# A change to a kernel

A Trainium2 kernel in raw Bass. Each change is traced through the code before it is run; then its result is given, and at the end why.

## The inputs

From the reference program:

~~~python
D_MODEL = 1024
BATCH = 1
SEQ = 256
DEPTH = 2
GRID_W = 64
CTX_LEN = 256
HEAD_DIM = 64
A_HEADS = 8
A_KV_HEADS = 2
A_GROUP = A_HEADS // A_KV_HEADS
B_HEADS = 4
C_GROUPS = 4
C_GROUP_DIM = 64
C_WIDTH = C_GROUPS * C_GROUP_DIM
POOL_WINDOWS = (2, 4, 8, 16)
NA_WIN_ROWS = 8
NA_WIN_COLS = 16
Q_BLOCK = 128
ROPE_THETA = 10000.0
AXIS_ROPE_DIM = HEAD_DIM // 2
N_BRANCHES = 3
D_FF = 2816
N_EXPERTS = 8
TOP_K = 2
D_FF_EXPERT = 3584
N_DENSE_LAYERS = (DEPTH + 1) // 2
N_MOE_LAYERS = DEPTH // 2
EPS = 1e-6
A_Q = A_HEADS * HEAD_DIM
A_KV = A_KV_HEADS * HEAD_DIM
B_W = B_HEADS * HEAD_DIM
IN_SPLITS = (A_Q, A_KV, A_KV, B_W, B_W, B_W, C_WIDTH, N_BRANCHES * D_MODEL)
IN_COLS = sum(IN_SPLITS)
kernel_name = "hybrid_parallel_gqa_natten_pool_moe_diffusion"
_drawn_inputs = setup_inputs
def setup_inputs(seed: int = 0) -> dict:
    key = jax.random.key(seed)
    ks = jax.random.split(key, 32)
    f32 = jnp.float32
    D = D_MODEL
    def nrm(k, shape, scale):
        return jax.random.normal(k, shape, f32) * scale
    return {
        "x": nrm(ks[0], (BATCH, SEQ, D), 1.0),
        "c": nrm(ks[1], (BATCH, D), 1.0),
        "ctx": nrm(ks[2], (BATCH, CTX_LEN, D), 1.0),
        "c_ctx": nrm(ks[3], (D,), 1.0),
        "w_mod": nrm(ks[4], (DEPTH, D, 6 * D), 0.5 * D ** -0.5),
        "b_mod": nrm(ks[5], (DEPTH, 6 * D), 0.02),
        "norm1_g": 1.0 + nrm(ks[6], (DEPTH, D), 0.02),
        "norm2_g": 1.0 + nrm(ks[7], (DEPTH, D), 0.02),
        "w_in": nrm(ks[8], (DEPTH, D, IN_COLS), D ** -0.5),
        "q_norm_g": 1.0 + nrm(ks[9], (DEPTH, HEAD_DIM), 0.02),
        "k_norm_g": 1.0 + nrm(ks[10], (DEPTH, HEAD_DIM), 0.02),
        "na_rel_bias": nrm(ks[11], (DEPTH, B_HEADS, 2 * NA_WIN_ROWS - 1, 2 * NA_WIN_COLS - 1), 0.5),
        "pool_w": nrm(ks[12], (DEPTH, C_GROUPS, C_GROUP_DIM, C_GROUP_DIM), C_GROUP_DIM ** -0.5),
        "pool_scale": 1.0 + nrm(ks[13], (DEPTH, C_WIDTH), 0.1),
        "w_branch_a": nrm(ks[14], (DEPTH, A_Q, D), A_Q ** -0.5),
        "w_branch_b": nrm(ks[15], (DEPTH, B_W, D), B_W ** -0.5),
        "w_branch_c": nrm(ks[16], (DEPTH, C_WIDTH, D), C_WIDTH ** -0.5),
        "w_out": nrm(ks[17], (DEPTH, D, D), D ** -0.5),
        "ffn_w1": nrm(ks[18], (N_DENSE_LAYERS, D, D_FF), D ** -0.5),
        "ffn_w3": nrm(ks[19], (N_DENSE_LAYERS, D, D_FF), D ** -0.5),
        "ffn_w2": nrm(ks[20], (N_DENSE_LAYERS, D_FF, D), D_FF ** -0.5),
        "router_w": nrm(ks[21], (N_MOE_LAYERS, D, N_EXPERTS), D ** -0.5),
        "router_b": nrm(ks[22], (N_MOE_LAYERS, N_EXPERTS), 0.01),
        "moe_w1": nrm(ks[23], (N_MOE_LAYERS, N_EXPERTS, D, D_FF_EXPERT), D ** -0.5),
        "moe_w3": nrm(ks[24], (N_MOE_LAYERS, N_EXPERTS, D, D_FF_EXPERT), D ** -0.5),
        "moe_w2": nrm(ks[25], (N_MOE_LAYERS, N_EXPERTS, D_FF_EXPERT, D), D_FF_EXPERT ** -0.5),
        "final_g": 1.0 + nrm(ks[26], (D,), 0.02),
    }
def setup_inputs(seed=0):
    import zlib
    import numpy as np
    out = dict(_drawn_inputs(seed))
    spreads = {}
    factors = {'norm1_g': 7.039,
     'norm2_g': 3.814,
     'q_norm_g': 8.0,
     'k_norm_g': 8.0,
     'na_rel_bias': 5.724,
     'router_b': 4.63,
     'final_g': 2.79}
    for name, (base, spread) in spreads.items():
        noise = np.random.default_rng([zlib.crc32(name.encode()), seed]).standard_normal(out[name].shape)
        drawn = base * np.exp(spread * noise) if base else spread * noise
        out[name] = __import__('jax').numpy.asarray(drawn.astype(out[name].dtype))
    for name, factor in factors.items():
        out[name] = (out[name] * factor).astype(out[name].dtype)
    return out
~~~

## The kernel

This version passes the check below. Parts that the changes do not touch are left out, as marked.

~~~python
from contextlib import ExitStack
import numpy as np
import concourse.bass as bass
from concourse import mybir
F32 = mybir.dt.float32
F32R = mybir.dt.float32r
I32 = mybir.dt.int32
ALU = mybir.AluOpType
ACT = mybir.ActivationFunctionType
AX = mybir.AxisListType.X
P = 128
D = 1024
DC = D // P
S = 256
T = 2 * S
CTX, LAT = 0, 1
DEPTH = 2
HD = 64
GRID_W = 64
KEY_TILES = T // P
# ... lines 21 to 25 left out
GROUPS = F_EXPERT // 256
SLOTS = 96
PASSES = -(-S // SLOTS)
# ... lines 29 to 35 left out
MASKED = -1e30
# ... lines 37 to 43 stand in the diff
VEC_COLS = {}
# ... lines 45 to 47 left out
        VEC_COLS[_name, _l] = (_at, _at + _n)
        _at += _n
for _name, _n in (("final", DC), ("cond", 2 * DC), ("rw", DC * N_EXPERTS), ("rb", N_EXPERTS)):
    VEC_COLS[_name] = (_at, _at + _n)
    _at += _n
# ... lines 53 to 80 stand in the diff
            slabs.append(("in", layer, s))
# ... lines 82 to 84 left out
        fills.extend(("in", layer, n) for n in [("bk", 0), ("bk", 1)])
        fills.extend(("qkb", layer, j) for j in range(5))
# ... lines 87 to 100 stand in the diff
            slabs.extend(("in", layer, W_IN_GATE + 4 * b + j) for b in range(3))
            fills.extend(("gate", layer, j, b, m) for b in range(3) for m in range(2))
            slabs.append(("proj", layer, j))
            fills.extend(("proj", layer, j, b, m) for b in range(3) for m in range(2))
        for j in range(4):
            slabs.append(("out", layer, j))
# ... lines 107 to 126 stand in the diff
    return {k: n for n, k in enumerate(slabs)}, {k: n for n, k in enumerate(fills)}
# ... lines 128 to 130 left out
SHARED.sort(key=SPLITS.get)
# ... lines 132 to 138 stand in the diff
            b, j = divmod(s - W_IN_GATE, 4)
# ... lines 140 to 148 left out
EXPERT_SLABS = []
# ... lines 150 to 159 left out
STREAM = []
# ... lines 161 to 168 left out
def build(nc, a):
    with ExitStack() as ctx:
        base = -(-nc.sbuf_base // 32) * 32
        def at(name, kb, shape, dt=F32):
            return nc.alloc_sbuf_tensor_at(name, shape, dt, offset=base + -(-int(kb * 1024) // 32) * 32)
# ... lines 174 to 180 left out
        Y = at("Y", 56, [P, DC, T])
        QK = at("QK", 72, [P, 5, T])
        BQ = at("BQ", 82, [P, 2, T])
        BK = at("BK", 86, [P, 2, T])
        V = at("V", 90, [P, KEY_TILES, 384])
# ... lines 186 to 195 left out
        H = at("H", 132, [P, DC, T])
# ... lines 197 to 203 stand in the diff
        TMP = at("TMP", 184, [P, 2, T])
# ... lines 205 to 207 left out
        CONST = at("CONST", 189, [P, N_CONST])
# ... lines 209 to 215 stand in the diff
            small[name] = at(f"s_{name}", kb, [P, n])
# ... lines 217 to 244 left out
        def const(name, p0=0, p1=P):
            lo, hi = CONST_COLS[name]
            return CONST[p0:p1, lo:hi]
# ... lines 248 to 250 left out
        ident, ones, eps = const("ident"), const("ones"), const("eps")
        MOD = [small["mod0"], small["mod1"]]
# ... lines 253 to 256 left out
        turned = [psum(f"turned{i}", [P, 512]) for i in range(2)]
        pv_bank = psum("pv_bank", [P, 512])
        consts_in, vecs_in, x_in, pool_in = sem("consts_in"), sem("vecs_in"), sem("x_in"), sem("pool_in")
# ... lines 260 to 268 left out
        L = range(DEPTH)
# ... lines 270 to 285 left out
        turned_out_act = [sem(f"turned_out_act{l}") for l in L]
        turned_out_dve = [sem(f"turned_out_dve{l}") for l in L]
        pv_full = [sem(f"pv_full{l}") for l in L]
        y_ready = [sem(f"y_ready{l}") for l in L]
# ... lines 290 to 303 left out
        def acc(key):
            return bank[FILLS[key] % BANKS]
        def wait_full(eng, key):
            n = FILLS[key]
            eng.wait_ge(full[n % BANKS], n // BANKS + 1)
        def wait_taken(eng, key):
            n = FILLS[key]
            eng.wait_ge(free[n % BANKS], n // BANKS + 1)
        def freed(key):
            return free[FILLS[key] % BANKS]
# ... lines 314 to 372 left out
        def _(sp):
# ... lines 374 to 416 left out
            def wait_split(k, i):
                sp.wait_ge(moe_lo_dve, i * N_EXPERT_SLABS + k + 1)
                sp.wait_ge(moe_lo_pool, i * N_EXPERT_SLABS + k + 1)
# ... lines 420 to 423 left out
            def stream_load(k):
                kind, n = STREAM[k][:2]
                src, row = (a["moe_up"], (2 * n + STREAM[k][2]) * P) if kind == "up" else (a["moe_w2"], n * P)
                sp.dma_start(moe_slab[k % MOE_RING][:].rearrange("p k n -> p (k n)"), src[row:row + P, :])\
                    .then_inc(moe_in[k % MOE_RING], 16)
# ... lines 429 to 435 stand in the diff
                sp.wait_ge(moe_lo_dve, k - MOE_RING + 1)
                sp.wait_ge(moe_lo_pool, k - MOE_RING + 1)
# ... lines 438 to 441 left out
            overflow_steps(sp, overflow, lambda: [sp.sem_inc(s, 16 * ROUNDS) for s in moe_in])
            for c in range(0, DC, 2):
                sp.wait_ge(out_ready, c + 2)
                sp.dma_start(a["out"][:, S * c:S * (c + 2)], OUT[:, c:c + 2, :].rearrange("p k n -> p (k n)"))\
                    .then_inc(out_done, 16)
            sp.wait_ge(out_done, 16 * DC // 2)
# ... lines 448 to 503 left out
        def _(pe):
            def fill(key):
                n = FILLS[key]
                if n >= BANKS:
                    pe.wait_ge(free[n % BANKS], n // BANKS)
                return bank[n % BANKS]
            def filled(ins, key):
                ins.then_inc(full[FILLS[key] % BANKS], 1)
            def slab(key):
                if is_split(key):
                    wait_parts(pe, key)
                    return w_hi[SPLITS[key] % 2], w_lo[SPLITS[key] % 2]
                n = SLABS[key]
                pe.wait_ge(slab_in[n % RING], 16 * (n // RING + 1))
                return (ring[n % RING],)
# ... lines 519 to 532 left out
            def chain(out, pairs):
                last = len(pairs) - 1
# ... lines 535 to 554 stand in the diff
                pe.wait_ge(sq_summed[key], DC - 1)
# ... lines 556 to 560 left out
                for t in range(tiles):
# ... lines 562 to 569 stand in the diff
                ALL = slice(None)
# ... lines 571 to 623 left out
            def qk_bcast(layer):
                tq = 4 if layer == 0 else 2
                for j in range(5):
# ... lines 627 to 629 left out
                    for t in range(tq if j < 4 else 4):
                        col = 2 * (j * tq + t)
# ... lines 632 to 636 left out
            def rope(layer):
                for j in range(5):
                    out = fill(("rope", layer, j))
                    wait_taken(pe, ("qkb", layer, j))
# ... lines 641 to 677 stand in the diff
                        pe.wait_ge(turned_out_dve[layer], u)
                    tiles = 4 if stream == LAT else 2
                    for t in range(tiles):
                        b, n = divmod(t, tiles // 2)
                        for qt in range(2):
# ... lines 683 to 713 stand in the diff
# ... lines 714 to 731 left out
            def merge(layer):
                lo, hi = x_range(layer)
                nq = hi - lo
                for j in range(4):
                    for b in range(3):
                        w = slab(("in", layer, W_IN_GATE + 4 * b + j))
                        for m in range(2):
                            key = ("gate", layer, j, b, m)
                            out = fill(key)
                            filled(split_chain(out[:, 0:nq], [
                                ([t[:, k, P * m:P * m + P] for t in w], [t[:, k, lo:hi] for t in (H_HI, H_LO)])
# ... lines 743 to 749 stand in the diff
# ... lines 750 to 754 left out
            def out_proj(layer):
                nq = S * len(streams_of(layer))
                wait_taken(pe, ("proj", layer, 3, 2, 1))
                for j in range(4):
                    (w,) = slab(("out", layer, j))
                    for m in range(2):
                        key = ("out", layer, j, m)
                        out = fill(key)
# ... lines 763 to 769 stand in the diff
                        for name in ("w1", "w3"):
                            w = slab((name, part, s))
                            for m in range(2):
                                key = (name, part, s, m)
                                out = fill(key)
                                for k in range(DC):
                                    if part == 0 and s == 0 and name == "w1" and m == 0:
                                        pe.wait_ge(h_lo_ready[0, 2], k + 1)
# ... lines 778 to 785 stand in the diff
                        w = [t[:].rearrange("p k n -> p (k n)")[:, 0:n * 256].rearrange("p (k n) -> p k n", k=n)
                             for t in slab(("w2", part, j))]
                        for m in range(2):
                            key = ("down", part, j, m)
                            out = fill(key)
# ... lines 791 to 798 stand in the diff
# ... lines 799 to 805 left out
                for i in range(4):
                    out = fill(("turn", i))
                    t, half = divmod(i, 2)
# ... lines 809 to 898 left out
            def expert(e, i, again):
# ... lines 900 to 917 left out
                for n in range(4):
# ... lines 919 to 924 left out
# ... lines 925 to 932 stand in the diff
# ... lines 933 to 942 left out
            for i in range(4):
                wait_taken(pe, ("turn", i))
# ... lines 945 to 964 left out
        def _(act):
# ... lines 966 to 1013 left out
            def in_proj(layer):
# ... lines 1015 to 1036 left out
                af(small["qks"][:, 0:cols], acc(("qkstat", layer))[:, 0:cols], ACT.Sqrt, scale=1.0 / HD, bias=eps)\
                    .then_inc(freed(("qkstat", layer)), 1)
                for m in range(2):
                    key = ("in", layer, ("bk", m))
                    wait_full(act, key)
                    af(BK[:, m, :], acc(key)[:], ACT.Copy).then_inc(freed(key), 1)
                high_part()
                for m in range(2):
                    key = ("in", layer, ("bv", m))
                    wait_full(act, key)
                    af(V[:, 2 * m:2 * m + 2, P:384], acc(key)[:].rearrange("p (t n) -> p t n", t=2), ACT.Copy)\
                        .then_inc(freed(key), 1)
                for m in (range(2) if layer == 0 else (1,)):
                    key = ("in", layer, ("u", m))
                    wait_full(act, key)
# ... lines 1052 to 1060 stand in the diff
                    for t in range(2):
                        col = 2 * u + t
                        if stream == LAT:
                            key = ("score", layer, u, t)
                            src, n = acc(key)[:], T
                        else:
                            key = ("score", layer, u, 0)
                            src, n = acc(key)[:, S * t:S * t + S], S
                        ins = af(PR[:, u % 2, t, 0:n], src, ACT.Exp, bias=small["nm"][:, col:col + 1],
                                 accum_out=small["rs"][:, col:col + 1])
# ... lines 1071 to 1101 stand in the diff
                    key = ("pool", layer, p)
                    wait_full(act, key)
                    af(DT[:, p, 0:nq], acc(key)[:, 0:nq], ACT.Copy).then_inc(freed(key), 1)
                for p in range(2):
# ... lines 1106 to 1108 left out
                    af(Y[:, 6 + p, 0:nq], acc(key)[:, 0:nq], ACT.Copy, scale=VEC[:, lo:lo + 1])\
                        .then_inc(freed(key), 1)
# ... lines 1111 to 1268 left out
        def _(dve):
            v = nc.vector
            seq = [0]
            def link(ins):
# ... lines 1273 to 1292 stand in the diff
                lo = VEC_COLS[f"g{w}", layer][0]
                g = VEC[:, lo:lo + DC].unsqueeze(2).to_broadcast([P, DC, 2])
                v.scalar_tensor_tensor(
                    small[f"scale{w}"][:].rearrange("p (a b) -> p a b", b=2),
                    MOD[layer][:, 16 * part:16 * part + 16].rearrange("p (a b) -> p a b", b=2),
                    1.0, g, ALU.add, ALU.mult).then_inc(scale_ready, 1)
            def norm(key, lo, hi):
                tiles = (hi - lo) // P
                n = FILLS["stat", key]
                dve.wait_ge(free[n % BANKS], n // BANKS + 1)
# ... lines 1303 to 1320 stand in the diff
                if c > 1:
# ... lines 1322 to 1324 left out
            def residuals(layer, part, keys, norm_key):
                for c, key in enumerate(keys):
# ... lines 1327 to 1334 stand in the diff
                lo, hi = x_range(layer)
                for j in range(5):
# ... lines 1337 to 1339 left out
                    v.tensor_copy(QK[:, j, 0:n], acc(key)[:, 0:n]).then_inc(freed(key), 1)
                    if layer == 1 and j % 2:
                        low_half(2 + j // 2)
                for m in range(2):
                    key = ("in", layer, ("av", m))
                    wait_full(dve, key)
                    v.tensor_copy(V[:, 2 * m:2 * m + 2, 0:P],
                                  acc(key)[:].rearrange("p (t n) -> p t n", t=2)[:, :, P:2 * P])\
                        .then_inc(freed(key), 1)
# ... lines 1349 to 1357 left out
                    v.tensor_tensor(view, view, const("wmask").unsqueeze(1).to_broadcast([P, 16, GRID_W]), ALU.add)\
                        .then_inc(bias_ready[layer], 1)
            def qk_norm(layer):
# ... lines 1361 to 1369 left out
                for j in range(5):
# ... lines 1371 to 1374 left out
                    v.scalar_tensor_tensor(QK[:, j, 0:n], QK[:, j, 0:n], gain, acc(key)[:, 0:n], ALU.mult, ALU.mult)\
                        .then_inc(freed(key), 1)
                if layer == 1:
                    low_half(6)
                for j in range(5):
# ... lines 1380 to 1383 left out
                    v.tensor_tensor(small["t1"][:], acc(key)[:, 0:S], const("sin"), ALU.mult).then_inc(freed(key), 1)
# ... lines 1385 to 1387 left out
                    v.tensor_tensor(x, x, small["t1"][:], ALU.add).then_inc(qk_ready[layer], 1)
                    dve.wait_ge(qk_ready[layer], j + 1)
# ... lines 1390 to 1396 stand in the diff
                            key = ("score", layer, u, t)
# ... lines 1398 to 1404 stand in the diff
                                wait_full(dve, key)
                            src = acc(key)[:, S * t:S * t + S]
                        ins = v.reduce_max(small["mx"][:, col:col + 1], src, AX)
                    link(ins)
# ... lines 1409 to 1415 stand in the diff
                    n = T if stream == LAT else S
                    for t in range(2):
                        p = PR[:, u % 2, t, 0:n]
# ... lines 1419 to 1440 stand in the diff
                if layer == 1:
# ... lines 1442 to 1460 left out
            def residual(layer, part, key, c):
# ... lines 1462 to 1467 left out
                ins.then_inc(freed(key), 1)
            def feed_forward():
                q = 0
                for part, n in enumerate(PART_CHUNKS):
                    for s in range(n // 2):
                        for m in range(2):
# ... lines 1474 to 1477 left out
                                dve.wait_ge(hid_lo_ready, q - 3)
# ... lines 1479 to 1486 stand in the diff
                rb = vec("rb").unsqueeze(1).to_broadcast([P, 2, 8])
                lg = R1
                link(v.tensor_tensor(lg[:], acc(("logit",))[:, 0:16].rearrange("p (t e) -> p t e", t=2), rb, ALU.add))
                dve.sem_inc(freed(("logit",)), 1)
# ... lines 1491 to 1592 left out
            def expert(e, i, again):
# ... lines 1594 to 1614 left out
# ... lines 1615 to 1628 stand in the diff
# ... lines 1629 to 1657 left out
def constants():
    c = np.zeros((P, N_CONST), np.float32)
    def put(name, value):
        lo, hi = CONST_COLS[name]
        c[:, lo:hi] = value
# ... lines 1663 to 1678 left out
    col = p % GRID_W
# ... lines 1680 to 1682 left out
    put("iota", np.arange(PASSES * SLOTS))
# ... lines 1684 to 1689 stand in the diff
            lo, hi = max(out - w // 2, 0), min(out - w // 2 + w, S)
# ... lines 1691 to 1694 left out
def slabs(w):
# ... lines 1696 to 1707 left out
    cols = (heads[:, None] * HD + np.arange(HD)).reshape(-1)
# ... lines 1709 to 1716 left out
    for part, n in enumerate(PART_CHUNKS):
# ... lines 1718 to 1726 left out
    def put(name, value):
        lo, hi = VEC_COLS[name]
        vecs[:, lo:hi] = value
# ... lines 1730 to 1766 left out
~~~

## The check

Each version is built for the chip and then run in the instruction-level simulator with its race detector on. The run must end, and the outputs must be finite and agree with the reference within bounds. A version can fail by a data race, a semaphore race, a deadlock, NaN or inf, wrong values, a read of memory that it has not written, or a refusal by the build. The simulator fills memory that was never written with NaN and refuses most reads of bytes that still belong to an earlier tile. The race detector takes semaphore waits and drains, with what follows from them, as order. Queue order serves between TensorE's matmuls and transposes, except in the row-tile case below; on another engine it does not order a compute instruction's write after an earlier compute instruction's read, whatever the distance. It also counts as data races, when nothing orders them, two engines on one PSUM bank and 32-partition quadrant, reads included; two matmuls from different row tiles of one tiling mode into one bank and quadrant; and two Pool instructions in which different Q7 cores both read or both write the same 16 partitions, the cores being counted from each operand's start partition. A wait on an engine's compute instruction covers its earlier compute instructions. Most reads of SBUF or PSUM bytes last written under another tensor's name are refused, padding included.

## Change 1, to the kernel above

~~~diff
--- before.py
+++ after.py
@@ -37,7 +37,7 @@
 CONST_COLS = {}
 _at = 0
 for _name, _n in (("ident", P), ("ones", P), ("perm", P), ("before", P), ("blk2", 2), ("cos", S), ("sin", S),
-                  ("wmask", GRID_W), ("iota", PASSES * SLOTS), ("lower", 64), ("eps", 1)):
+                  ("wmask", GRID_W), ("iota", PASSES * SLOTS), ("lower", 64), ("eps", 1), ("fold", 4)):
     CONST_COLS[_name] = (_at, _at + _n)
     _at += _n
 N_CONST = _at
@@ -53,28 +53,37 @@
 N_VEC = _at
 W_IN_Q = (0, 1)
 W_IN_KV, W_IN_BQ, W_IN_BK, W_IN_BV, W_IN_U, W_IN_GATE = 2, 3, 4, 5, 6, 7
-MOD_AT_START, MOD_IN_ATTENTION, MOD_IN_FFN = range(8), range(8, 32), range(34, 42)
-MOD_IN_NORM = {(0, 1): (), (0, 2): (32, 33), (1, 1): (42, 43), (1, 2): (44, 45, 46, 47)}
+MOD_PAIRS = 24
+MOD_AT_START = range(4)
+def attention_pairs(layer):
+    streams = (LAT, CTX) if layer == 0 else (LAT,)
+    return [(b, j, s) for b, n in (("A", 4), ("B", 2)) for j in range(n) for s in streams]
 def attention_units(layer):
-    streams = (LAT, CTX) if layer == 0 else (LAT,)
-    return [(b, h, s) for b, n in (("A", 8), ("B", 4)) for s in streams for h in range(n)]
+    return [(b, j, g, s) for b, j, s in attention_pairs(layer) for g in range(2)]
+MOD_IN_ATTENTION = (range(4, 16), range(16, 22))
+MOD_IN_NORM = (22, 23)
 def is_split(slab):
     return slab[0] in ("in", "w1", "w3", "w2")
 def schedule():
     slabs, fills = [], []
-    def mod(n):
-        slabs.append(("mod", n))
-        fills.append(("mod", n))
-        if n % 4 == 3:
-            fills.append(("turned_mod", n // 4))
+    def mod(i):
+        slabs.extend([("mod", 2 * i), ("mod", 2 * i + 1)])
+        fills.append(("mod", i))
+    def turned_mod(g):
+        fills.append(("turned_mod", g))
     def norm(key):
         fills.extend([("stat", key), ("bcast", key)])
         if key == (0, 2):
             slabs.extend([("w1", 0, 0), ("w3", 0, 0)])
-        for n in MOD_IN_NORM[key]:
-            mod(n)
-    for n in MOD_AT_START:
-        mod(n)
+        if key == (1, 2):
+            for i in MOD_IN_NORM:
+                mod(i)
+            turned_mod(11)
+    for i in MOD_AT_START:
+        mod(i)
+        if i == 2:
+            turned_mod(0)
+    turned_mod(1)
     for layer in range(DEPTH):
         norm((layer, 1))
         for s in range(7):
@@ -87,14 +96,19 @@
         fills.extend(("in", layer, n) for n in [("bv", 0), ("bv", 1)])
         fills.extend(("rope", layer, j) for j in range(5))
         fills.extend(("in", layer, ("u", m)) for m in range(layer, 2))
-        units = attention_units(layer)
-        for u in range(2):
-            fills.extend(("score", layer, u, q) for q in range(2 if units[u][2] == LAT else 1))
-        for u in range(len(units)):
-            if u + 2 < len(units):
-                fills.extend(("score", layer, u + 2, q) for q in range(2 if units[u + 2][2] == LAT else 1))
-            if layer == 0:
-                mod(MOD_IN_ATTENTION[u])
+        pairs = attention_pairs(layer)
+        def scores(p, t):
+            if p < len(pairs) and (pairs[p][2] == LAT or t == 0):
+                fills.extend(("score", layer, 2 * p + g, t) for g in range(2))
+        scores(0, 0)
+        scores(0, 1)
+        for p in range(len(pairs)):
+            scores(p + 1, 0)
+            if p and p % 2 == 0:
+                turned_mod(MOD_IN_ATTENTION[layer][p - 1] // 2)
+            mod(MOD_IN_ATTENTION[layer][p])
+            scores(p + 1, 1)
+        turned_mod(MOD_IN_ATTENTION[layer][-1] // 2)
         fills.extend(("pool", layer, p) for p in range(2))
         fills.extend(("poolw", layer, p) for p in range(2))
         for j in range(4):
@@ -107,20 +121,14 @@
             fills.extend(("out", layer, j, m) for m in range(2))
         norm((layer, 2))
         if layer == 0:
-            later = list(MOD_IN_FFN)
             for part, n in enumerate(PART_CHUNKS):
                 for s in range(n // 2):
                     if (part, s) != (0, 0):
                         slabs.extend([("w1", part, s), ("w3", part, s)])
                     fills.extend([("w1", part, s, 0), ("w1", part, s, 1), ("w3", part, s, 0), ("w3", part, s, 1)])
-                    if later:
-                        mod(later.pop(0))
                 for j in range(4):
                     slabs.append(("w2", part, j))
                     fills.extend(("down", part, j, m) for m in range(2))
-                    if later:
-                        mod(later.pop(0))
-            assert not later
     fills.append(("logit",))
     fills.extend(("turn", i) for i in range(4))
     fills.append(("prefix",))
@@ -132,7 +140,7 @@
 def last_fill(slab):
     kind = slab[0]
     if kind == "mod":
-        return slab
+        return ("mod", slab[1] // 2)
     if kind == "in":
         _, layer, s = slab
         if s >= W_IN_GATE:
@@ -197,7 +205,7 @@
         BIAS = at("BIAS", 148, [P, 2, 4, S])
         POOL = at("POOL", 156, [P, 2, 4, S])
         PR = at("PR", 164, [P, 2, 2, T])
-        PT = at("PT", 172, [P, 2, 4, S])
+        PT = at("PT", 172, [P, 4, 4, S])
         QK_SQ = at("QK_SQ", 164, [P, 5, T])
         SQ_SUM = at("SQ_SUM", 176, [P, T])
         SQ = at("SQ", 180, [P, 2, T])
@@ -209,7 +217,7 @@
         VEC = at("VEC", 195, [P, N_VEC])
         kb = 195 + N_VEC * 4 / 1024
         small = {}
-        for name, n in (("cond", 32 * DC), ("modrow", 256), ("mod0", 96), ("mod1", 96), ("scale1", 2 * DC), ("scale2", 2 * DC),
+        for name, n in (("cond", 32 * DC), ("modrow", 1024), ("mod0", 96), ("mod1", 96), ("scale1", 2 * DC), ("scale2", 2 * DC),
                         ("rms", 4), ("rrms", 4), ("qks", 40), ("qkr", 40), ("gq8", 1),
                         ("mx", 48), ("nm", 48), ("rs", 48), ("ri", 48), ("t1", S)):
             kb = -(-kb * 1024 // 32) * 32 / 1024
@@ -429,7 +437,7 @@
             wait_full(sp, ("out", 1, 3, 1))
             for k in range(RING, MOE_RING):
                 stream_load(k)
-            wait_full(sp, ("mod", 47))
+            wait_full(sp, ("mod", MOD_PAIRS - 1))
             for k in range(RING):
                 stream_load(k)
             for k in range(MOE_RING, len(STREAM)):
@@ -535,20 +543,25 @@
                 for k, (lhs, rhs) in enumerate(pairs):
                     ins = mm(out, lhs, rhs, start=k == 0, stop=k == last)
                 return ins
-            def mod(n):
-                (w,), out, q = slab(("mod", n)), fill(("mod", n)), n % 4
-                filled(chain(out[32 * q:32 * q + 32, 0:256],
-                             [(small["cond"][:, 32 * k:32 * k + 32], w[:, k, :]) for k in range(DC)]), ("mod", n))
-                if q == 3:
-                    key = ("turned_mod", n // 4)
-                    out = fill(key)
-                    if n == 3:
-                        pe.wait_ge(consts_in, 16)
-                    for back in range(4):
-                        wait_taken(pe, ("mod", n - back))
+            def mod(i):
+                w, out = [slab(("mod", 2 * i + n))[0] for n in range(2)], fill(("mod", i))
+                for k in range(DC):
+                    for n in range(2):
+                        q = 2 * n + k % 2
+                        ins = mm(out[32 * q:32 * q + 32, 0:256], small["cond"][:, 32 * k:32 * k + 32], w[n][:, k, :],
+                                 start=k < 2, stop=k >= DC - 2)
+                filled(ins, ("mod", i))
+            def turned_mod(g):
+                out = fill(("turned_mod", g))
+                if g == 0:
+                    pe.wait_ge(consts_in, 16)
+                for q in range(2):
+                    wait_taken(pe, ("mod", 2 * g + q))
                     for m in range(2):
-                        ins = nc.tensor.transpose(out[:, P * m:P * m + P], small["modrow"][:, P * m:P * m + P], ident)
-                    filled(ins, key)
+                        row = 512 * (g % 2) + 256 * q + P * m
+                        ins = mm(out[:, 8 * q + 4 * m:8 * q + 4 * m + 4], small["modrow"][:, row:row + P], const("fold"),
+                                 start=True, stop=True)
+                filled(ins, ("turned_mod", g))
             def norm(key, lo, hi):
                 tiles = (hi - lo) // P
                 out = fill(("stat", key))
@@ -562,8 +575,10 @@
                     ins = mm(out[:, P * t:P * t + P], small["rrms"][:, t:t + 1].to_broadcast([P, P]), ident,
                              start=True, stop=True)
                 filled(ins, ("bcast", key))
-                for n in MOD_IN_NORM[key]:
-                    mod(n)
+                if key == (1, 2):
+                    for i in MOD_IN_NORM:
+                        mod(i)
+                    turned_mod(11)
             def in_proj(layer):
                 lo, hi = x_range(layer)
                 first = [True]
@@ -641,37 +656,40 @@
                     c = lat_col(layer) if j < 4 else S
                     ins = mm(out[:, 0:S], const("perm"), QK[:, j, c:c + S], start=True, stop=True)
                     filled(ins, ("rope", layer, j))
-            def place(branch, h):
+            def place(branch, j):
                 if branch == "A":
-                    g = h // 4
-                    return QK[:, h % 4], HD * g, QK[:, 4], HD * g, h % 4
-                return BQ[:, h // 2], HD * (h % 2), BK[:, h // 2], P + HD * h, 4 + h // 2
+                    return QK[:, j], (QK[:, 4], QK[:, 4]), (0, HD)
+                return BQ[:, j], (BK[:, j], BK[:, j]), (P + 2 * HD * j, P + 2 * HD * j + HD)
             def attention(layer):
-                units = attention_units(layer)
+                pairs = attention_pairs(layer)
                 c_lat = lat_col(layer)
-                def scores(u):
-                    branch, h, stream = units[u]
-                    q, p0, k, _, _ = place(branch, h)
-                    col = c_lat if stream == LAT else 0
-                    if u == 0:
+                def scores(p, t):
+                    if p == len(pairs) or (pairs[p][2] == CTX and t):
+                        return
+                    branch, j, stream = pairs[p]
+                    q, keys, _ = place(branch, j)
+                    if p == 0 and t == 0:
                         pe.wait_ge(qk_ready[layer], 5)
-                    if branch == "B" and h == 0:
+                    if branch == "B" and j == 0 and t == 0:
                         for name in ("bq", "bk"):
                             for m in range(2):
                                 wait_taken(pe, ("in", layer, (name, m)))
-                    for t in range(2):
-                        lhs = q[p0:p0 + HD, col + P * t:col + P * t + P]
-                        if stream == LAT:
-                            out = fill(("score", layer, u, t))
-                            filled(mm(out[:], lhs, k[p0:p0 + HD, :], start=True, stop=True), ("score", layer, u, t))
-                        else:
-                            if t == 0:
-                                out = fill(("score", layer, u, 0))
-                            ins = mm(out[:, S * t:S * t + S], lhs, k[p0:p0 + HD, 0:S], start=True, stop=True)
-                    if stream == CTX:
-                        filled(ins, ("score", layer, u, 0))
+                    outs = [fill(("score", layer, 2 * p + g, t)) for g in range(2)]
+                    half = [slice(HD * g, HD * g + HD) for g in range(2)]
+                    if stream == LAT:
+                        for g in range(2):
+                            lhs = q[half[g], c_lat + P * t:c_lat + P * t + P]
+                            filled(mm(outs[g][:], lhs, keys[g][half[g], :], start=True, stop=True),
+                                   ("score", layer, 2 * p + g, t))
+                        return
+                    for qt in range(2):
+                        for g in range(2):
+                            ins = mm(outs[g][:, S * qt:S * qt + S], q[half[g], P * qt:P * qt + P],
+                                     keys[g][half[g], 0:S], start=True, stop=True)
+                            if qt == 1:
+                                filled(ins, ("score", layer, 2 * p + g, 0))
                 def turn(u):
-                    stream = units[u][2]
+                    stream = pairs[u // 2][2]
                     pe.wait_ge(p_ready[layer], u + 1)
                     if u:
                         pe.wait_ge(turned_out_act[layer], u)
@@ -683,31 +701,36 @@
                             ins = nc.tensor.transpose(turned[b][:, S * n + P * qt:S * n + P * qt + P],
                                                       PR[:, u % 2, qt, P * t:P * t + P], ident)
                     ins.then_inc(turned_full[layer], 1)
-                def values(u):
-                    branch, h, stream = units[u]
-                    _, p0, _, vcol, _ = place(branch, h)
-                    pe.wait_ge(turned_out_act[layer], u + 1)
-                    pe.wait_ge(turned_out_dve[layer], u + 1)
-                    if u == 0:
+                def values(p):
+                    branch, j, stream = pairs[p]
+                    cols = place(branch, j)[2]
+                    pe.wait_ge(turned_out_act[layer], 2 * p + 2)
+                    pe.wait_ge(turned_out_dve[layer], 2 * p + 2)
+                    if p == 0:
                         for name in (("av", 0), ("av", 1), ("bv", 0), ("bv", 1)):
                             wait_taken(pe, ("in", layer, name))
                     else:
-                        pe.wait_ge(y_ready[layer], u)
+                        pe.wait_ge(y_ready[layer], p)
                     tiles = 4 if stream == LAT else 2
-                    ins = chain(pv_bank[p0:p0 + HD, 0:S],
-                                [(V[:, t, vcol:vcol + HD], PT[:, u % 2, t, :]) for t in range(tiles)])
+                    for t in range(tiles):
+                        for g in range(2):
+                            ins = mm(pv_bank[HD * g:HD * g + HD, 0:S], V[:, t, cols[g]:cols[g] + HD],
+                                     PT[:, (2 * p + g) % 4, t, :], start=t == 0, stop=t == tiles - 1)
                     ins.then_inc(pv_full[layer], 1)
-                scores(0)
-                scores(1)
-                for u in range(len(units)):
-                    if u + 2 < len(units):
-                        scores(u + 2)
-                    if u:
-                        values(u - 1)
-                    turn(u)
-                    if layer == 0:
-                        mod(MOD_IN_ATTENTION[u])
-                values(len(units) - 1)
+                scores(0, 0)
+                scores(0, 1)
+                for p in range(len(pairs)):
+                    scores(p + 1, 0)
+                    turn(2 * p)
+                    if p:
+                        values(p - 1)
+                    if p and p % 2 == 0:
+                        turned_mod(MOD_IN_ATTENTION[layer][p - 1] // 2)
+                    mod(MOD_IN_ATTENTION[layer][p])
+                    scores(p + 1, 1)
+                    turn(2 * p + 1)
+                values(len(pairs) - 1)
+                turned_mod(MOD_IN_ATTENTION[layer][-1] // 2)
             def pooling(layer):
                 if layer == 0:
                     pe.wait_ge(pool_in, 16)
@@ -743,7 +766,7 @@
                                 for k in range(DC)]), key)
                     (w,) = slab(("proj", layer, j))
                     if j == 0:
-                        pe.wait_ge(y_ready[layer], len(attention_units(layer)))
+                        pe.wait_ge(y_ready[layer], len(attention_pairs(layer)))
                         for p in range(2):
                             wait_taken(pe, ("poolw", layer, p))
                     for b in range(3):
@@ -763,7 +786,6 @@
                         filled(chain(out[:, 0:nq], [(w[:, k, P * m:P * m + P], M[:, k, 0:nq])
                                                     for k in range(DC)]), key)
             def feed_forward():
-                later = list(MOD_IN_FFN)
                 done = 0
                 for part, n in enumerate(PART_CHUNKS):
                     for s in range(n // 2):
@@ -778,8 +800,6 @@
                                     ins = products(out[:], [t[:, k, P * m:P * m + P] for t in w],
                                                    [t[:, k, :] for t in (H_HI, H_LO)], k == 0, k == DC - 1)
                                 filled(ins, key)
-                        if later:
-                            mod(later.pop(0))
                     done += n
                     pe.wait_ge(hid_lo_ready, done)
                     for j in range(4):
@@ -791,8 +811,6 @@
                             filled(split_chain(out[:], [
                                 ([t[:, k, P * m:P * m + P] for t in w], [t[:, k, :] for t in (HID_HI, HID_LO)])
                                 for k in range(n)]), key)
-                        if later:
-                            mod(later.pop(0))
             def route():
                 out = fill(("logit",))
                 for t in range(2):
@@ -925,8 +943,11 @@
                     scatter_quarter(n)
                 pe.wait_ge(x_added, i * 4 + 4)
             pe.wait_ge(cond_ready, 1)
-            for n in MOD_AT_START:
-                mod(n)
+            for i in MOD_AT_START:
+                mod(i)
+                if i == 2:
+                    turned_mod(0)
+            turned_mod(1)
             for layer in L:
                 norm((layer, 1), 0, T)
                 in_proj(layer)
@@ -1052,9 +1073,9 @@
                     af(U[:, 2 * m:2 * m + 2, :], acc(key)[:].rearrange("p (t n) -> p t n", t=2), ACT.Copy)\
                         .then_inc(freed(key), 1)
             def attention(layer):
-                units = attention_units(layer)
+                pairs = attention_pairs(layer)
                 def exps(u):
-                    stream = units[u][2]
+                    stream = pairs[u // 2][2]
                     act.wait_ge(nm_ready[layer], u + 1)
                     if u >= 2:
                         act.wait_ge(turned_full[layer], u - 1)
@@ -1071,31 +1092,31 @@
                         if stream == LAT or t == 1:
                             ins.then_inc(freed(key), 1)
                 def turned_out(u):
-                    stream = units[u][2]
+                    stream = pairs[u // 2][2]
                     act.wait_ge(turned_full[layer], u + 1)
-                    if u >= 2:
-                        act.wait_ge(pv_full[layer], u - 1)
+                    if u >= 4:
+                        act.wait_ge(pv_full[layer], u // 2 - 1)
                     n = 2 if stream == LAT else 1
-                    af(PT[:, u % 2, 0:n, :], turned[0][:, 0:S * n].rearrange("p (t n) -> p t n", t=n), ACT.Copy)\
+                    af(PT[:, u % 4, 0:n, :], turned[0][:, 0:S * n].rearrange("p (t n) -> p t n", t=n), ACT.Copy)\
                         .then_inc(turned_out_act[layer], 1)
-                def result(u):
-                    branch, h, stream = units[u]
-                    p0 = HD * (h // 4) if branch == "A" else HD * (h % 2)
-                    chunk = h % 4 if branch == "A" else 4 + h // 2
+                def result(p):
+                    branch, j, stream = pairs[p]
+                    chunk = j if branch == "A" else 4 + j
                     col = lat_col(layer) if stream == LAT else 0
-                    act.wait_ge(pv_full[layer], u + 1)
-                    af(Y[p0:p0 + HD, chunk, col:col + S], pv_bank[p0:p0 + HD, 0:S], ACT.Copy)\
-                        .then_inc(y_ready[layer], 1)
+                    act.wait_ge(pv_full[layer], p + 1)
+                    af(Y[:, chunk, col:col + S], pv_bank[:, 0:S], ACT.Copy).then_inc(y_ready[layer], 1)
                 exps(0)
-                for u in range(len(units)):
-                    if u + 1 < len(units):
-                        exps(u + 1)
-                    if u:
-                        result(u - 1)
-                    turned_out(u)
+                for p in range(len(pairs)):
+                    exps(2 * p + 1)
+                    turned_out(2 * p)
+                    if p:
+                        result(p - 1)
+                    if p + 1 < len(pairs):
+                        exps(2 * p + 2)
+                    turned_out(2 * p + 1)
                 for _ in range(2):
                     high_part()
-                result(len(units) - 1)
+                result(len(pairs) - 1)
             def pooling(layer):
                 nq = S * len(streams_of(layer))
                 for p in range(2):
@@ -1273,20 +1294,23 @@
                 seq[0] += 1
                 ins.then_inc(dve_seq, 1)
                 dve.wait_ge(dve_seq, seq[0])
-            def mod(n):
-                rows = slice(32 * (n % 4), 32 * (n % 4) + 32)
-                wait_full(dve, ("mod", n))
-                v.tensor_copy(small["modrow"][rows, :], acc(("mod", n))[rows, 0:256]).then_inc(freed(("mod", n)), 1)
-                if n % 4 < 3:
-                    return
-                key = ("turned_mod", n // 4)
+            def mod(i):
+                row = 256 * (i % 4)
+                wait_full(dve, ("mod", i))
+                v.tensor_copy(small["modrow"][:, row:row + 256], acc(("mod", i))[:, 0:256]).then_inc(freed(("mod", i)), 1)
+            def turned_mod(g):
+                key = ("turned_mod", g)
                 wait_full(dve, key)
-                layer, g = divmod(n // 4, 6)
-                lo = VEC_COLS["bmod", layer][0] + 8 * g
-                src = acc(key)[:, 0:2 * P].rearrange("p (m q r) -> p q m r", m=2, q=4)[:, :, :, 0:2]
-                b = VEC[:, lo:lo + 8].rearrange("p (q m) -> p q m", q=4).unsqueeze(3).to_broadcast([P, 4, 2, 2])
-                v.tensor_tensor(MOD[layer][:, 16 * g:16 * g + 16].rearrange("p (q m r) -> p q m r", q=4, m=2),
-                                src, b, ALU.add).then_inc(freed(key), 1)
+                layer, part = divmod(g, 6)
+                lo = VEC_COLS["bmod", layer][0] + 8 * part
+                for q in range(2):
+                    src = acc(key)[:, 8 * q:8 * q + 8].rearrange("p (m s r) -> p s m r", m=2, s=2)
+                    b = VEC[:, lo + 4 * q:lo + 4 * q + 4].rearrange("p (s m) -> p s m", s=2).unsqueeze(3)\
+                        .to_broadcast([P, 2, 2, 2])
+                    c = 16 * part + 8 * q
+                    ins = v.tensor_tensor(MOD[layer][:, c:c + 8].rearrange("p (s m r) -> p s m r", s=2, m=2),
+                                          src, b, ALU.add)
+                ins.then_inc(freed(key), 1)
             def scale(layer, w):
                 wait_taken(dve, ("turned_mod", 6 * layer + (1 if w == 1 else 4)))
                 part = 1 if w == 1 else 4
@@ -1303,18 +1327,17 @@
                 v.reciprocal(small["rrms"][:, 0:tiles], small["rms"][:, 0:tiles]).then_inc(rrms_ready[key], 1)
                 wait_full(dve, ("bcast", key))
                 streams = 2 if lo == 0 else 1
-                mods = list(MOD_IN_NORM[key])
                 for c in range(DC):
                     if c >= 2:
                         dve.wait_ge(h_ready[key], streams * (c - 1))
                     v.tensor_tensor(TMP[:, c % 2, 0:hi - lo], XT[:, c, lo:hi], acc(("bcast", key))[:, 0:hi - lo],
                                     ALU.mult).then_inc(tmp_ready[key], 1)
-                    if c in (1, 3, 5) and mods:
-                        mod(mods.pop(0))
+                    if key == (1, 2) and c in (3, 5):
+                        mod(MOD_IN_NORM[c // 2 - 1])
                 dve.wait_ge(tmp_ready[key], DC)
                 dve.sem_inc(freed(("bcast", key)), 1)
-                for n in mods:
-                    mod(n)
+                if key == (1, 2):
+                    turned_mod(11)
             def sum_squares(key, lo, hi, c):
                 dve.wait_ge(sq_ready[key], c + 1)
                 n = hi - lo
@@ -1327,8 +1350,6 @@
                     residual(layer, part, key, c)
                     if norm_key and c >= 2:
                         sum_squares(norm_key, *x_range(layer), c - 1)
-                    if c % 2 and later and norm_key != (layer, 2):
-                        mod(later.pop(0))
                 if norm_key:
                     sum_squares(norm_key, *x_range(layer), DC - 1)
             def in_proj(layer):
@@ -1390,7 +1411,7 @@
             def attention(layer):
                 units = attention_units(layer)
                 def maxima(u):
-                    branch, h, stream = units[u]
+                    branch, j, g, stream = units[u]
                     for t in range(2):
                         col = 2 * u + t
                         if stream == LAT:
@@ -1398,7 +1419,7 @@
                             wait_full(dve, key)
                             src = acc(key)[:]
                             if branch == "B":
-                                link(v.tensor_tensor(acc(key)[:, S:T], acc(key)[:, S:T], BIAS[:, t, h, :], ALU.add))
+                                link(v.tensor_tensor(acc(key)[:, S:T], acc(key)[:, S:T], BIAS[:, t, 2 * j + g, :], ALU.add))
                         else:
                             key = ("score", layer, u, 0)
                             if t == 0:
@@ -1409,7 +1430,7 @@
                     v.tensor_scalar(small["nm"][:, 2 * u:2 * u + 2], small["mx"][:, 2 * u:2 * u + 2], -1.0, None,
                                     ALU.mult).then_inc(nm_ready[layer], 1)
                 def normalise(u):
-                    stream = units[u][2]
+                    stream = units[u][3]
                     for q in range(2 if stream == LAT else 1):
                         wait_taken(dve, ("score", layer, u, q))
                     link(v.reciprocal(small["ri"][:, 2 * u:2 * u + 2], small["rs"][:, 2 * u:2 * u + 2]))
@@ -1419,22 +1440,30 @@
                         ins = v.tensor_scalar(p, p, small["ri"][:, 2 * u + t:2 * u + t + 1], None, ALU.mult)
                     ins.then_inc(p_ready[layer], 1)
                 def turned_out(u):
-                    stream = units[u][2]
+                    stream = units[u][3]
                     dve.wait_ge(turned_full[layer], u + 1)
-                    if u >= 2:
-                        dve.wait_ge(pv_full[layer], u - 1)
+                    if u >= 4:
+                        dve.wait_ge(pv_full[layer], u // 2 - 1)
                     n = 2 if stream == LAT else 1
-                    v.tensor_copy(PT[:, u % 2, n:2 * n, :], turned[1][:, 0:S * n].rearrange("p (t n) -> p t n", t=n))\
+                    v.tensor_copy(PT[:, u % 4, n:2 * n, :], turned[1][:, 0:S * n].rearrange("p (t n) -> p t n", t=n))\
                         .then_inc(turned_out_dve[layer], 1)
+                pairs = len(units) // 2
+                mods = MOD_IN_ATTENTION[layer]
                 maxima(0)
                 maxima(1)
-                for u in range(len(units)):
-                    normalise(u)
-                    if u + 2 < len(units):
-                        maxima(u + 2)
-                    turned_out(u)
-                    if layer == 0:
-                        mod(MOD_IN_ATTENTION[u])
+                for p in range(pairs):
+                    normalise(2 * p)
+                    normalise(2 * p + 1)
+                    turned_out(2 * p)
+                    if p and p % 2 == 0:
+                        turned_mod(mods[p - 1] // 2)
+                    if p + 1 < pairs:
+                        maxima(2 * p + 2)
+                    mod(mods[p])
+                    turned_out(2 * p + 1)
+                    if p + 1 < pairs:
+                        maxima(2 * p + 3)
+                turned_mod(mods[-1] // 2)
             def merge(layer):
                 nq = S * len(streams_of(layer))
                 gates = [W_IN_GATE + 4 * b + j for j in range(4) for b in range(3)]
@@ -1479,8 +1508,6 @@
                             v.tensor_tensor(HID[:, q % 4, :], SILU[:, m, :], acc(k3)[:], ALU.mult)\
                                 .then_inc(freed(k3), 1)
                             q += 1
-                        if later:
-                            mod(later.pop(0))
                     residuals(0, 5, [("down", part, c // 2, c % 2) for c in range(DC)], (1, 1) if part == 2 else None)
             def route():
                 wait_full(dve, ("logit",))
@@ -1615,14 +1642,16 @@
                 half_tokens()
                 for n in range(4):
                     add_quarter(n, 4 * i + n + 1)
-            later = list(MOD_IN_FFN)
             v.memset(small["cond"][:], 0.0).then_inc(cond_zeroed, 1)
             dve.wait_ge(vecs_in, 16)
-            for n in MOD_AT_START:
-                if n == 4:
+            for i in MOD_AT_START:
+                if i == 2:
                     for c in range(1, DC):
                         sum_squares((0, 1), 0, T, c)
-                mod(n)
+                mod(i)
+                if i == 2:
+                    turned_mod(0)
+            turned_mod(1)
             for layer in L:
                 scale(layer, 1)
                 norm((layer, 1), 0, T)
@@ -1684,6 +1713,7 @@
     e = np.arange(8)
     put("lower", (e[None, :] < e[:, None]).reshape(1, 64))
     put("eps", EPS)
+    put("fold", (p[:, None] // 64 == np.arange(4)[None, :] // 2) & (p[:, None] % 32 == np.arange(4)[None, :] % 2))
     pool = np.zeros((S, 4, S), np.float32)
     for g, w in enumerate((2, 4, 8, 16)):
         for out in range(S):
~~~

### Trace

1. The hunks in order.
- CONST gains `("fold", 4)`, columns of SBUF const.
- The schedule works in pairs: `attention_pairs`, 24 mod pairs, 12 `turned_mod` groups, and new MOD ranges. This alters FILLS, and so fills' banks and counts.
- The FFN mods are removed from `schedule`, and `last_fill` maps mod slab n to pair n // 2.
- PT becomes `[P, 4, 4, S]`, and `modrow` goes from 256 to 1024 columns.
- SP waits for mod pair 23.
- PE `mod` uses four column quadrants, and `turned_mod` uses matmuls with `fold`.
- PE `norm`, `scores`, `turn`, `values`, the attention loop, merge's `y_ready` count and the FFN are altered.
- ACT attention works per pair, and Y takes full 128-row writes.
- DVE `mod`, `turned_mod`, norm, residuals, attention and FFN are altered.
- `put("fold", ...)` fills the new constant.

2. Mod arithmetic. For slab n of a pair, chunk k goes to quadrant `q = 2 * n + k % 2`, with `start=k < 2` and `stop=k >= DC - 2`. Each quadrant therefore gets four products, the first with start. Four groups are open in one bank. The Trainium skill's PSUM page states that groups in different quadrants of a bank are independent, so the starts do not harm each other.
`fold[p, c]` is 1 where `p // 64 == c // 2` and `p % 32 == c % 2`. Column 2s+r thus sums rows 64s+r and 64s+32+r, which are the even-k and odd-k halves of slab s, stream r. The DVE view `(m s r) -> p s m r` matches columns 4m+2s+r. The other rows are zero, because `cond` is zeroed. This closes.

3. Is `modrow` overwritten too early? Mod i writes columns 256*(i % 4) and replaces pair i-4. DVE has waited for `turned_mod((i-4)//2)` by then: at the start group 0 follows mod 2 and group 1 follows mod 3. In layer 0, mod 8 (p=4) needs group 2, taken at p=2. In layer 1, mod 22 needs group 9, taken at p=4. On PE, `wait_taken(pe, ("mod", 2 * g + q))` orders the read after the copy. This closes.

4. Are the groups complete in time? Layer 0 attention gives p=2 → 5//2 = 2, up to p=10 → 13//2 = 6, and the tail 15//2 = 7. Layer 1 gives 8, 9 and the tail 10, and the norm gives 11. Layer 1's first norm needs 6 and 7, which exist by then. This closes.

5. PT now spans 172 to 188 KiB, over SQ_SUM (176), SQ (180) and TMP (184 to 188); CONST is at 189. Those three serve the norms, before `in_proj` and after `out_proj`, and TMP also DVE's `merge`, after attention. PT writes wait on `turned_full`, behind PE's projections. Each PT slot is filled before `values` reads it. Slot u % 4 is reused at u+4 after `pv_full >= u // 2 - 1`, where u=4 needs 1, that is `values(0)`. Allocations in the omitted lines cannot be checked.

6. Space. `modrow` grows by 3072 bytes. The `small` list comes to 2056 padded columns, 8224 bytes, after 195 KiB and VEC. N_VEC and the later allocations are omitted, so the total cannot be formed. CONST is 512+2+512+64+288+64+1+4 = 1447 columns, 5788 bytes, below the 6144 available before VEC.

7. Heads. For A, pair j takes heads j and 4+j, keys QK[:,4] halves, V columns 0 and 64, and Y chunk j. For B, heads are 2j and 2j+1, V columns 128+128j and +64, and chunk 4+j. This agrees with the removed `place`. The two score row tiles (partitions 0 and 64) write two consecutive fills, so different banks. `values` uses two 64-row output groups with 128-row contraction, in disjoint quadrants. This closes.

8. Bank counts. `turned` takes two [P, 512] fp32 tiles and `pv_bank` one, which is three of the eight 2 KiB banks in the Trainium skill's PSUM page. The rotating `bank` list can have at most five. Its defining lines are omitted; BANKS = 5 is the largest value that leaves the three others their own banks.
`fill(key)` for fill n waits until fill n - BANKS is freed. Score fills are freed only by ACT's `exps`.

9. Layer 0, first trips, with fills numbered from 0 at attention's start. Pair 0 LAT takes fills 0-3. At p=0, the CTX pair 1 takes 4 and 5, and mod takes 6. Fill 5 needs fill 0 freed by `exps(0)`, which needs only fills 0 and 2. At p=1 (next pair LAT): 7, 8, mod 9, then 10, 11. Fill 11 needs 6, freed by DVE mod(4). At p=2: CTX 12, 13, turned_mod 14, mod 15, with no t=1 fills. In layer 0 the even p, which carry `turned_mod`, always precede a CTX pair. Each wait is met.

10. Layer 1, where every pair is LAT. Pair 0 takes fills 0-3. p=0: 4, 5, mod 6, then 7, 8. Fill 8 needs 3, freed by `exps(1)`. p=1: 9, 10, mod 11, 12, 13. Fill 13 needs 8, freed by `exps(3)`, which runs at the head of ACT's p=1. These pass.
p=2: `scores(3, 0)` takes 14 = (u6, t0) and 15 = (u7, t0). `turned_mod(8)` takes 16 and mod(18) takes 17. `scores(3, 1)` takes 18 = (u6, t1) and 19 = (u7, t1).

11. Can fill 19 be granted? With five banks it needs fill 14 freed. Fill 14 is freed by `exps(6)` at t=0, which first does `act.wait_ge(nm_ready[layer], u + 1)`, here 7. That comes from `maxima(6)`, which does `wait_full(dve, key)` for both t=0 (fill 14) and t=1 (fill 18).
Is fill 18 written before PE waits for 19? The line is `outs = [fill(("score", layer, 2 * p + g, t)) for g in range(2)]`, and the matmuls come after it. Both waits are therefore issued on PE before the matmul of fill 18.

12. The cycle: PE stands at the free count for fill 14's bank; ACT stands in `exps(6)` at `nm_ready` 7; DVE stands in `maxima(6)` at fill 18; fill 18's matmul sits behind PE's wait. No other instruction frees fill 14. The previous fills do not save it: the count is n // BANKS on that one bank. The cycle depends on no timing. Fewer than five banks would only tighten it.

13. Remaining places. `y_ready` counts 6 or 12 pairs, matching `result`. DVE's norm handles mods 22 and 23 at c=3 and c=5, then group 11, as on PE. The removed FFN mods go from schedule, PE and DVE alike. These close.

14. Weighing. The unseen space total and unseen allocations are only possibilities. The hold-and-wait in layer 1 attention at p=2 is certain with at most five rotating banks: the added `turned_mod` fill makes six fills from (u6, t0) to (u7, t1), and both `fill` waits precede the first matmul. Forecast: the kernel hangs there, with PE, ACT and DVE each waiting for the next.

Verdict before the run: it deadlocks (chance of passing: 4 in 100).

### Result

The version deadlocked.

~~~text
DeadlockException: Deadlock detected!
simulate(): machine quiescent with 16 timeline(s) still parked — deadlock:
  Core 0: ACT waits for DVE, DVE waits for PE, PE waits for ACT.
  The program has branches, so an instruction said to be still to come may never run.
  Core 0: ACT is stuck at I-18144 (EventSemaphore, just before kernel.py:1090): nm_ready1 (Sem172) is 6 and must be >= 7. DVE I-21671 (TensorScalarPtr, kernel.py:1430) would add 1, but comes 1 instruction after I-21669, where DVE is stuck; 5 more instructions would add to it.
  Core 0: DVE is stuck at I-21669 (TensorReduce, kernel.py:1428): full3 (Sem121) is 52 and must be >= 53. PE I-8901 (Matmult, kernel.py:682) would add 1, but PE is stuck at it; 17 more instructions would add to it.
  Core 0: PE is stuck at I-8901 (Matmult, kernel.py:682): free4 (Sem127) is 51 and must be >= 52. ACT I-18145 (Activation, kernel.py:1090) would add 1, but comes 1 instruction after I-18144, where ACT is stuck; 17 more instructions would add to it.
  Core 0: PL is stuck at I-2673 (EventSemaphore, just b
~~~

## Trying a fix

Steps 10 to 12 found it. `nm_ready1` at 6 is `exps(6)`. `full3` at 53 is fill 263, and `free4` at 52 gates fill 264: steps 11's fills 18 and 19, with five banks. The parked PE matmul I-8901 is fill 18's own, behind fill 19's wait.

~~~diff
--- before.py
+++ after.py
@@ -675,12 +675,13 @@
                             for m in range(2):
                                 wait_taken(pe, ("in", layer, (name, m)))
-                    outs = [fill(("score", layer, 2 * p + g, t)) for g in range(2)]
                     half = [slice(HD * g, HD * g + HD) for g in range(2)]
                     if stream == LAT:
                         for g in range(2):
+                            out = fill(("score", layer, 2 * p + g, t))
                             lhs = q[half[g], c_lat + P * t:c_lat + P * t + P]
-                            filled(mm(outs[g][:], lhs, keys[g][half[g], :], start=True, stop=True),
+                            filled(mm(out[:], lhs, keys[g][half[g], :], start=True, stop=True),
                                    ("score", layer, 2 * p + g, t))
                         return
+                    outs = [fill(("score", layer, 2 * p + g, t)) for g in range(2)]
                     for qt in range(2):
                         for g in range(2):
~~~

Fill 18's matmul now precedes the wait for fill 19. `maxima(6)` can finish, and `exps(6)`, whose `turned_full` 5 comes from the earlier `turn(4)`, frees fill 14. At p=4 the same order frees fill 25 for fill 30. Fill numbers and matmul order stay, the two heads still use separate banks and row tiles, and the context path is unchanged. The risk is a fault after layer 1's attention, which the failed run never reached. Chance of passing: 87 in 100.

The patched version passed the check.

The run confirms the cure in the simulator; the patched version was not run on a chip. Each latent fill is now followed by its own matmul, and no order is added. Given up is the assurance that both heads' banks are granted before either matmul is issued, so a wait may fall between the two row tiles. The context path keeps both waits first, and needs no mending: there one fill holds all of a head's scores.

## Why change 1 failed

The rule that decides the case is the code's own: `fill` waits for the release of the fill five earlier, so on an in-order engine a fill's wait must not stand before a matmul on which that release depends.

Before the change, `scores(u)` took each latent fill just before its own matmul, and layer 1's attention had no `mod` or `turned_mod` fills between its scores. The line with `outs` took the first protection away, and the added fills took the second.

A chip would hang too (not run): the waits are in the program, and the Trainium skill's hang page names unsatisfiable semaphore waits as a cause.

The trace in hindsight. The forecast was right. Steps 10 to 12 decided it, and they hold. Step 8 rested on a left-out line for the bank count: it inferred at most five from eight banks less three. The name `free4` shows at least five, so the count is settled. Steps 5 and 6 left the space total and unseen allocations open; this build reached the simulator, and the patched version, which passed, changes neither, so both are settled for the check. The trace named no second fault, and the patched run showed none.

To carry over. When fills are inserted between the parts that one consumer needs together, or a fill's wait is moved ahead of an earlier part's write, count the rotating fills from the first part to the last fill whose wait stands before the final part's write; here that is 14 to 19, although `maxima(6)` itself needs only 14 and 18. If that span exceeds the bank count and the first is freed only after the final part is written, the ring deadlocks.
